# A change to a kernel

A Trainium2 kernel in Tile for eight cores. Each change is traced through the code before it is run; then its result is given, and at the end why.

## The inputs

From the reference program:

~~~python
D_MODEL = 1024
BATCH = 1
SEQ = 512
DEPTH = 2
CTX_LEN = 256
GRID_W = 64
N_MOD = 9
ATTN_WIDTH = 512
CONV_WIDTH = 256
FOURIER_WIDTH = 256
MIX_WIDTH = ATTN_WIDTH + CONV_WIDTH + FOURIER_WIDTH
N_HEADS = 4
HEAD_DIM = 64
V_DIM = 2 * HEAD_DIM
QK_WIDTH = N_HEADS * 2 * HEAD_DIM
V_WIDTH = N_HEADS * V_DIM
ATTN_IN = 2 * QK_WIDTH + V_WIDTH
CONV_IN = 2 * CONV_WIDTH
IN_WIDTH = ATTN_IN + CONV_IN + FOURIER_WIDTH
CONV_K = 31
FOURIER_GROUPS = 4
FOURIER_GDIM = FOURIER_WIDTH // FOURIER_GROUPS
D_FF = 2816
ROPE_BASE = 10000.0
ROT_AXIS = HEAD_DIM // 2
Q_BLOCK = 128
EPS = 1e-6
kernel_name = "hybrid_diffattn_conformer_fnet_macaron_dit"
~~~

The reference program's inputs, by name, type and shape, before any split over the cores:

~~~text
x: bfloat16 [1, 512, 1024]
c: bfloat16 [1, 1024]
ctx: bfloat16 [1, 256, 1024]
c_ctx: bfloat16 [1024]
w_ada: bfloat16 [2, 1024, 9216]
b_ada: bfloat16 [2, 9216]
g_ffn1: bfloat16 [2, 1024]
g_mix: bfloat16 [2, 1024]
g_ffn2: bfloat16 [2, 1024]
w_ffn1_gate: bfloat16 [2, 1024, 2816]
w_ffn1_up: bfloat16 [2, 1024, 2816]
w_ffn1_down: bfloat16 [2, 2816, 1024]
w_ffn2_gate: bfloat16 [2, 1024, 2816]
w_ffn2_up: bfloat16 [2, 1024, 2816]
w_ffn2_down: bfloat16 [2, 2816, 1024]
w_in: bfloat16 [2, 1024, 2304]
lambda_q1: bfloat16 [2, 64]
lambda_k1: bfloat16 [2, 64]
lambda_q2: bfloat16 [2, 64]
lambda_k2: bfloat16 [2, 64]
g_subln: bfloat16 [2, 128]
w_dw: bfloat16 [2, 31, 256]
b_dw: bfloat16 [2, 256]
g_conv_ln: bfloat16 [2, 256]
b_conv_ln: bfloat16 [2, 256]
w_pw: bfloat16 [2, 256, 256]
b_pw: bfloat16 [2, 256]
w_fourier: bfloat16 [2, 256, 256]
b_fourier: bfloat16 [2, 256]
w_out: bfloat16 [2, 1024, 1024]
g_final: bfloat16 [1024]
~~~

## The kernel

This version passes the check below.

~~~python
import math
import ml_dtypes
import numpy as np
import concourse.bass as bass
from concourse import mybir
BF = mybir.dt.bfloat16
F32 = mybir.dt.float32
F16 = mybir.dt.float16
F32R = mybir.dt.float32r
ACT = mybir.ActivationFunctionType
OP = mybir.AluOpType
AX = mybir.AxisListType
FFT = 2
GROUPS = [list(range(8))]
EPS = 1e-6
CORES = ("core_a", "core_b", "hbm")
NTOK = {"L": 64, "C": 32}
def input_shard_spec():
    return {
        "x": (None, CORES, None),
        "ctx": (None, CORES, None),
        "c": (None, CORES),
        "c_ctx": (CORES,),
        "w_ada": (None, CORES, None),
        "w_ffn1_gate": (None, None, CORES),
        "w_ffn1_up": (None, None, CORES),
        "w_ffn1_down": (None, CORES, None),
        "w_ffn2_gate": (None, None, CORES),
        "w_ffn2_up": (None, None, CORES),
        "w_ffn2_down": (None, CORES, None),
    }
def _bf(a):
    return np.ascontiguousarray(a.astype(np.float32).astype(ml_dtypes.bfloat16))
def _fp(a):
    return np.ascontiguousarray(a.astype(np.float32))
def _hf(a):
    return np.ascontiguousarray(a.astype(np.float16))
def _tables():
    t = {}
    n = np.arange(512)
    inv = 10000.0 ** (-np.arange(0, 32, 2, dtype=np.float64) / 32)
    ang_r = (n // 64)[:, None] * inv
    ang_c = (n % 64)[:, None] * inv
    cos = np.zeros((64, 512))
    sin = np.zeros((64, 512))
    for d in range(64):
        ang = ang_r if d < 32 else ang_c
        dd = d % 32
        cos[d] = np.cos(ang[:, dd % 16])
        sin[d] = np.sin(ang[:, dd % 16]) * (-1.0 if dd < 16 else 1.0)
    cos = np.concatenate([cos, cos])
    sin = np.concatenate([sin, sin])
    t["rope_k"] = _fp(np.stack([cos, sin], 1))
    qs = []
    for s in range(2):
        idx = np.concatenate([np.arange(o * 64 + s * 32, o * 64 + s * 32 + 32) for o in range(8)])
        qs.append(np.stack([cos[:, idx], sin[:, idx]], 1))
    t["rope_q"] = _fp(np.stack(qs))
    t["ident"] = _bf(np.eye(128))
    t["ident16"] = _hf(np.eye(128))
    for nm, size in (("L", 512), ("C", 256)):
        k = np.outer(np.arange(size), np.arange(size)) % size
        a = 2 * np.pi * k / size
        both = np.stack([np.cos(a), np.sin(a)], 1) / math.sqrt(size)
        t["dft" + nm] = _hf(both.reshape(size // 128, 128, 2, size).transpose(1, 0, 2, 3))
    dt = np.zeros((128, 4, 64))
    for r in range(4):
        for cp in range(64):
            for q in range(32):
                c = (r % 2) * 32 + q
                a = 2 * np.pi * ((c * cp) % 64) / 64
                dt[(r // 2) * 64 + cp, r, q] = math.cos(a) / 8
                dt[(r // 2) * 64 + cp, r, 32 + q] = -math.sin(a) / 8
    t["dt"] = _hf(dt)
    return t
def kernel(tc, ins, outs):
    from contextlib import ExitStack
    with ExitStack() as es:
        _Kernel(tc, ins, outs, es).run()
class _Kernel:
    def __init__(self, tc, ins, outs, es):
        self.tc, self.nc, self.ins, self.out = tc, tc.nc, ins, outs[0]
        self.const = es.enter_context(tc.sbuf_pool(name="const", bufs=1))
        self.wp = es.enter_context(tc.sbuf_pool(name="wp", bufs=1))
        self.ap = es.enter_context(tc.sbuf_pool(name="ap", bufs=1))
        self.pp = es.enter_context(tc.psum_pool(name="pp", bufs=2))
        self.ev = 0
    def st(self, pool, shape, dt, name, bufs=1, tag=None):
        return pool.tile(shape, dt, name=name, tag=tag or name, bufs=bufs)
    def ps(self, name="mm"):
        return self.pp.tile([128, 512], F32, name=name, tag=name, bufs=4 if name == "mm" else 2)
    def ps2(self):
        return self.pp.tile([128, 2, 512], F32, name="gu", tag="gu", bufs=2)
    def allgather(self, out, in_, name):
        with self.tc.collective(replica_groups=GROUPS, shared_outs=[out], sems=1, stream=name) as cc:
            (r,) = cc.sems
            inc = cc.remote_dma_broadcast_einops(out, in_, remote_sem=r, repeat="R p f -> S p R f")
            cc.wait_inc(r, inc, acquire=[out])
    def alltoall(self, out, in_, name):
        with self.tc.collective(replica_groups=GROUPS, shared_outs=[out], sems=1, stream=name) as cc:
            (r,) = cc.sems
            inc = cc.remote_dma_broadcast_einops(out, in_, remote_sem=r, rearrange="R p S f -> S p R f")
            cc.wait_inc(r, inc, acquire=[out])
    def setup(self):
        nc, ins = self.nc, self.ins
        self.pid = nc.partition_id()
        self.head = self.pid // 2
        self.half = self.pid % 2
        tab = _tables()
        self.xin = {}
        for st, nm in (("L", "x"), ("C", "ctx")):
            n = NTOK[st]
            t = self.st(self.ap, [n, 1024], BF, "xin" + st, tag="hid" + st)
            nc.sync.dma_start(out=t[:], in_=ins[nm][0])
            self.xin[st] = t
        craw = self.st(self.const, [128, 2], BF, "craw")
        nc.sync.dma_start(out=craw[:, 0:1], in_=ins["c"][0].rearrange("(p o) -> p o", o=1))
        nc.sync.dma_start(out=craw[:, 1:2], in_=ins["c_ctx"][:].rearrange("(p o) -> p o", o=1))
        self.cst = {}
        def table(name, eng):
            a = tab[name]
            t = self.st(self.const, list(a.shape), {"float32": F32, "float16": F16}.get(str(a.dtype), BF), "t_" + name)
            src = nc.inline_tensor(a, name="tab_" + name)
            eng.dma_start(out=t[:], in_=src[:])
            self.cst[name] = t
        table("ident", nc.scalar)
        self.rows, self.vec = {}, {}
        for l in range(2):
            r = self.st(self.const, [128, 128], BF, f"rows{l}")
            nc.vector.memset(r[:], 0.0)
            self.rows[l] = r
        self.vcol = {}
        pos = 0
        lay = [("b_ada", 72), ("g_ffn1", 8), ("g_mix", 8), ("g_ffn2", 8), ("g_conv_ln", 2), ("b_conv_ln", 2),
               ("b_pw", 2), ("b_dw", 2), ("b_fourier", 2), ("g_subln", 1), ("g_final", 8)]
        for nm, n in lay:
            self.vcol[nm] = pos
            for l in range(2):
                if nm == "g_final":
                    if l == 0:
                        continue
                    src = ins[nm][:]
                else:
                    src = ins[nm][l]
                nc.scalar.dma_start(out=self.rows[l][pos:pos + n, :], in_=src.rearrange("(c p) -> c p", p=128))
            pos += n
        self.ones = self.st(self.const, [128, 128], F32R, "ones")
        self.ones32 = self.st(self.const, [128, 128], F32, "ones32")
        nc.vector.memset(self.ones32[:], 1.0)
        nc.vector.tensor_copy(self.ones[:], self.ones32[:])
        self.ones16 = self.st(self.const, [128, 128], BF, "ones16")
        nc.vector.memset(self.ones16[:], 1.0)
        self.mhalf = self.st(self.const, [128, 1], F32, "mhalf")
        nc.gpsimd.memset(self.mhalf[:], -0.5)
        th = self.st(self.const, [128, 2], F32, "cth")
        nc.scalar.activation(out=th[:], in_=craw[:], func=ACT.Tanh, scale=0.5)
        nc.vector.tensor_scalar(out=th[:], in0=th[:], scalar1=0.5, scalar2=0.5, op0=OP.mult, op1=OP.add)
        self.sc = self.st(self.const, [128, 2, 2], F16, "sc")
        nc.vector.tensor_tensor(out=th[:], in0=th[:], in1=craw[:], op=OP.mult)
        nc.vector.tensor_copy(self.sc[:, 0], th[:])
        nc.vector.tensor_tensor(out=self.sc[:, 1], in0=th[:], in1=self.sc[:, 0], op=OP.subtract)
        self.res = {}
        self.xpay = {st: self.st(self.ap, [128, 8, NTOK[st]], BF, "xpay" + st, tag="h" + st) for st in ("L", "C")}
        for st in ("L", "C"):
            n = NTOK[st]
            r = self.st(self.const, [128, 8, n], F32, "res" + st)
            p = self.pp.tile([128, 8, n], BF, name="mm", tag="mm", bufs=4)
            for k in range(8):
                nc.tensor.transpose(p[:, k, :], self.xin[st][:, k * 128:(k + 1) * 128], self.cst["ident"][0:n, 0:n])
            nc.vector.tensor_copy(r[:], p[:])
            self.res[st] = r
            nc.scalar.copy(out=self.xpay[st][:], in_=p[:])
        for l in range(2):
            v = self.st(self.const, [128, 128], F32, f"vec{l}")
            p = self.pp.tile([128, 128], BF, name="mm", tag="mm", bufs=4)
            nc.tensor.transpose(p[:], self.rows[l][:], self.cst["ident"][:])
            nc.vector.tensor_copy(v[:], p[:])
            self.vec[l] = v
        self.hT = {}
        self.snd2, self.rcv2 = {}, {}
        for st in ("L", "C"):
            n = NTOK[st]
            t = self.st(self.const, [128, 8, n // 2 + n], F16, "snd2" + st)
            nc.gpsimd.memset(t[64:128], 0.0)
            self.snd2[st] = t
        self.mods = {}
        self.load_ada(0, 0)
        self.load_ffn(0, 1)
        self.load_ada(0, 1)
        self.table = table
        self.lam_setup()
    def load_ada(self, l, i):
        t = self.st(self.wp, [128, 3072], BF, "wada")
        self.nc.sync.dma_start(out=t[:], in_=self.ins["w_ada"][l, :, i * 3072:(i + 1) * 3072])
        self.wada = getattr(self, "wada", {})
        self.wada[l, i] = t
    def load_ffn(self, l, i):
        nc, ins = self.nc, self.ins
        g = self.st(self.wp, [128, 8, 352], BF, "wg", bufs=2)
        u = self.st(self.wp, [128, 8, 352], BF, "wu", bufs=2)
        d = self.st(self.wp, [128, 3, 1024], BF, "wd")
        nc.sync.dma_start(out=g[:], in_=ins[f"w_ffn{i}_gate"][l].rearrange("(k p) n -> p k n", p=128))
        nc.sync.dma_start(out=u[:], in_=ins[f"w_ffn{i}_up"][l].rearrange("(k p) n -> p k n", p=128))
        nc.sync.dma_start(out=d[:, 0:2], in_=ins[f"w_ffn{i}_down"][l, 0:256].rearrange("(k p) n -> p k n", p=128))
        nc.sync.dma_start(out=d[0:96, 2], in_=ins[f"w_ffn{i}_down"][l, 256:352])
        self.wffn = getattr(self, "wffn", {})
        self.wffn[l, i] = (g, u, d)
    def load_mix(self, l, table=None):
        nc, ins = self.nc, self.ins
        w = {}
        win = ins["w_in"][l]
        def cols(name, lo, n, dst):
            nc.sync.dma_start(out=dst, in_=win[:, lo].rearrange("(k p) n -> p k n", p=128))
        w["k"] = self.st(self.wp, [128, 8, 128], BF, "wk")
        cols("k", bass.ds(self.head * 128 + 512, 128), 128, w["k"][:])
        w["q"] = self.st(self.wp, [128, 8, 128], BF, "wq")
        cols("q", bass.ds(self.head * 128, 128), 128, w["q"][:])
        w["v"] = self.st(self.wp, [128, 8, 160], BF, "wv")
        cols("v", bass.ds(self.head * 128 + 1024, 128), 128, w["v"][:, :, 0:128])
        cols("f", bass.ds(self.pid * 32 + 2048, 32), 32, w["v"][:, :, 128:160])
        if table is not None:
            table("rope_k", nc.sync)
            table("ident16", nc.sync)
            a = _tables()["rope_q"]
            t = self.st(self.const, [128, 2, 256], F32, "t_rope_q")
            src = nc.inline_tensor(a, name="tab_rope_q")
            nc.sync.dma_start(out=t[:], in_=src[bass.ds(self.half, 1)].rearrange("o p a b -> p (o a) b"))
            self.cst["rope_q"] = t
            table("dftL", nc.sync)
            table("dftC", nc.sync)
            table("dt", nc.sync)
        w["conv"] = self.st(self.wp, [128, 8, 512], BF, "wconv")
        nc.sync.dma_start(out=w["conv"][:], in_=win[:, 1536:2048].rearrange("(k p) n -> p k n", p=128))
        w["pw"] = self.st(self.wp, [128, 2, 256], BF, "wpw")
        nc.sync.dma_start(out=w["pw"][:], in_=ins["w_pw"][l].rearrange("(k p) n -> p k n", p=128))
        w["f"] = self.st(self.wp, [128, 2, 256], BF, "wf")
        nc.sync.dma_start(out=w["f"][:], in_=ins["w_fourier"][l].rearrange("(k p) n -> p k n", p=128))
        w["dw"] = self.st(self.wp, [31, 256], BF, "wdw")
        nc.sync.dma_start(out=w["dw"][:], in_=ins["w_dw"][l])
        w["out"] = self.st(self.wp, [128, 8, 1024], BF, "wout")
        nc.sync.dma_start(out=w["out"][:], in_=ins["w_out"][l].rearrange("(k p) n -> p k n", p=128))
        self.wmix = getattr(self, "wmix", {})
        self.wmix[l] = w
    def lam_setup(self):
        nc, ins = self.nc, self.ins
        t = self.st(self.ap, [128, 4, 2, 64], BF, "lamv", tag="fft", bufs=FFT)
        for i, nm in enumerate(("lambda_q1", "lambda_k1", "lambda_q2", "lambda_k2")):
            nc.scalar.dma_start(out=t[:, i], in_=ins[nm][:, :].partition_broadcast(128))
        pr = self.st(self.ap, [128, 2, 2, 64], F32, "lamp", tag="fft", bufs=FFT)
        nc.vector.tensor_tensor(out=pr[:, 0], in0=t[:, 0], in1=t[:, 1], op=OP.mult)
        nc.vector.tensor_tensor(out=pr[:, 1], in0=t[:, 2], in1=t[:, 3], op=OP.mult)
        s = self.st(self.const, [128, 2, 2], F32, "lams")
        nc.vector.tensor_reduce(out=s[:], in_=pr[:], axis=AX.X, op=OP.add)
        nc.scalar.activation(out=s[:], in_=s[:], func=ACT.Exp)
        self.lam = self.st(self.const, [128, 2], F32, "lam")
        nc.vector.tensor_tensor(out=self.lam[:], in0=s[:, 0], in1=s[:, 1], op=OP.subtract)
        for l in range(2):
            li = 0.8 - 0.6 * math.exp(-0.3 * l)
            nc.vector.tensor_scalar(out=self.lam[:, l:l + 1], in0=self.lam[:, l:l + 1], scalar1=li, scalar2=None, op0=OP.add)
        self.lsc = self.st(self.const, [128, 2], F32, "lsc")
        nc.vector.tensor_scalar(out=self.lsc[:], in0=self.lam[:], scalar1=-1.0, scalar2=None, op0=OP.mult)
        nc.vector.tensor_tensor(out=self.lsc[:], in0=self.lsc[:], in1=self.lam[:], op=OP.max)
        nc.vector.tensor_scalar(out=self.lsc[:], in0=self.lsc[:], scalar1=1.0, scalar2=None, op0=OP.add)
        nc.vector.reciprocal(out=self.lsc[:], in_=self.lsc[:])
        nc.vector.tensor_tensor(out=self.lam[:], in0=self.lam[:], in1=self.lsc[:], op=OP.mult)
        self.leps = self.st(self.const, [128, 2], F32, "leps")
        nc.vector.tensor_tensor(out=self.leps[:], in0=self.lsc[:], in1=self.lsc[:], op=OP.mult)
        nc.vector.tensor_scalar(out=self.leps[:], in0=self.leps[:], scalar1=EPS, scalar2=None, op0=OP.mult)
    def do_mods(self, l, i):
        nc = self.nc
        w = self.wada[l, i]
        p = self.ps()
        for c in range(24):
            nc.tensor.matmul(p[:, 4 * c:4 * c + 4], lhsT=w[:, c * 128:(c + 1) * 128], rhs=self.sc[:].rearrange("p a b -> p (a b)"), start=True, stop=True)
        part = self.st(self.ap, [128, 48], F32, "modpart")
        pv = p[:, 0:96].rearrange("p (c h j) -> p c h j", h=2, j=2)
        nc.vector.tensor_copy(part[:].rearrange("p (c j) -> p c j", j=2), pv[:, :, 0, :])
        nc.vector.tensor_tensor(out=part[:].rearrange("p (c j) -> p c j", j=2), in0=part[:].rearrange("p (c j) -> p c j", j=2), in1=pv[:, :, 1, :], op=OP.add)
        allp = self.st(self.ap, [128, 8, 48], F32, "modall", tag="fft", bufs=FFT)
        self.allgather(allp[:], part[:], "M")
        m = self.st(self.const, [128, 3, 8, 2], F32, f"mod{l}{i}")
        mf = m[:].rearrange("p a b c -> p (a b c)")
        nc.vector.tensor_reduce(out=mf, in_=allp[:].rearrange("p r c -> p c r"), axis=AX.X, op=OP.add)
        bcol = self.vcol["b_ada"] + i * 24
        b = self.vec[l][:, bcol:bcol + 24]
        m2 = m[:].rearrange("p a b c -> p (a b) c")
        for j in range(2):
            nc.vector.tensor_tensor(out=m2[:, :, j], in0=m2[:, :, j], in1=b, op=OP.add)
        gcol = self.vcol[("g_ffn1", "g_mix", "g_ffn2")[i]]
        g = self.vec[l][:, gcol:gcol + 8]
        for j in range(2):
            nc.vector.scalar_tensor_tensor(out=m[:, 1, :, j], in0=m[:, 1, :, j], scalar=1.0, in1=g, op0=OP.add, op1=OP.mult)
        if i != 1:
            nc.vector.tensor_scalar(out=m[:, 2], in0=m[:, 2], scalar1=0.25, scalar2=None, op0=OP.mult)
        self.mods[l, i] = m
    def rstd(self, p, n, scale, name, eps=EPS, bufs=1):
        nc = self.nc
        v = self.st(self.ap, [128, n], F32, "rs_" + name, bufs=bufs)
        nc.vector.tensor_scalar(out=v[:], in0=p, scalar1=scale, scalar2=eps, op0=OP.mult, op1=OP.add)
        nc.gpsimd.tensor_tensor(out=v[:], in0=v[:], in1=self.mhalf[:].to_broadcast([128, n]), op=OP.pow)
        return v
    def norm_rstd(self, st):
        nc, n, res = self.nc, NTOK[st], self.res[st]
        sq = self.st(self.ap, [128, 8, n], F32R, "sq" + st)
        nc.scalar.activation(out=sq[:], in_=res[:], func=ACT.Square)
        p = self.ps()
        for k in range(8):
            nc.tensor.matmul(p[:, 0:n], lhsT=self.ones[:], rhs=sq[:, k], start=k == 0, stop=k == 7)
        return self.rstd(p[:, 0:n], n, 1.0 / 1024, "n" + st)
    def norm_gather(self, st, l, i):
        nc, n, res = self.nc, NTOK[st], self.res[st]
        m, j = self.mods[l, i], 0 if st == "L" else 1
        r = self.norm_rstd(st)
        xa = self.st(self.ap, [128, 8, n], F32, "xa" + st)
        nc.vector.tensor_tensor(out=xa[:], in0=res[:], in1=m[:, 1, :, j:j + 1].to_broadcast([128, 8, n]), op=OP.mult)
        nc.vector.tensor_tensor(out=xa[:], in0=xa[:], in1=r[:].unsqueeze(1).to_broadcast([128, 8, n]), op=OP.mult)
        split = (l, i) == (0, 1)
        hT = self.st(self.const, [128, 18 if split else 10, 8, n], F16, "hT" + st, tag="hT" + st)
        nc.gpsimd.memset(hT[:, 0], 0.0)
        nc.gpsimd.memset(hT[:, 9], 0.0)
        self.hT[st] = hT
        h = self.st(self.ap, [128, 8, n], F16, "h" + st)
        nc.vector.tensor_tensor(out=h[:], in0=xa[:], in1=m[:, 0, :, j:j + 1].to_broadcast([128, 8, n]), op=OP.add)
        self.allgather(hT[:, 1:9].rearrange("p r k t -> p r (k t)"), h[:].rearrange("p k t -> p (k t)"), st)
        if split:
            nc.vector.tensor_tensor(out=xa[:], in0=xa[:], in1=m[:, 0, :, j:j + 1].to_broadcast([128, 8, n]), op=OP.add)
            lo = self.st(self.ap, [128, 8, n], F16, "lo" + st, tag="sq" + st)
            nc.vector.tensor_tensor(out=lo[:], in0=xa[:], in1=h[:], op=OP.subtract)
            self.allgather(hT[:, 10:18].rearrange("p r k t -> p r (k t)"), lo[:].rearrange("p k t -> p (k t)"), st)
    def first_norm(self):
        nc = self.nc
        self.allx, self.alls = {}, {}
        for st in ("L", "C"):
            n = NTOK[st]
            r = self.norm_rstd(st)
            pay = self.xpay[st][:].rearrange("p k t -> p (k t)")
            np_ = 2 if st == "L" else 1
            w = 8 * n // np_
            self.allx[st] = []
            for q in range(np_):
                a = self.st(self.ap, [128, 8, w], BF, "allx" + st, tag="rcv", bufs=3)
                self.allgather(a[:], pay[:, q * w:(q + 1) * w], st)
                self.allx[st].append(a)
            rs = self.st(self.ap, [128, 8, n], F32, "alls" + st, tag="xa" + st)
            self.allgather(rs[:], r[:], st)
            self.alls[st] = rs
    def first_mod(self, st):
        nc, n = self.nc, NTOK[st]
        N = 8 * n
        m, j = self.mods[0, 0], 0 if st == "L" else 1
        hT = self.st(self.const, [128, 8, N], F32R, "hT32" + st, tag="hT" + st)
        per = 8 // len(self.allx[st])
        for k in range(8):
            src = self.allx[st][k // per][:, :, (k % per) * n:(k % per + 1) * n]
            t = self.st(self.ap, [128, N], F32, "fm" + st, tag="fft", bufs=FFT)
            nc.vector.scalar_tensor_tensor(out=t[:].rearrange("p (r t) -> p r t", r=8), in0=src, scalar=m[:, 1, k, j:j + 1], in1=self.alls[st][:], op0=OP.mult, op1=OP.mult)
            nc.scalar.activation(out=hT[:, k, :], in_=t[:], func=ACT.Identity, bias=m[:, 0, k, j:j + 1])
        self.hT32 = getattr(self, "hT32", {})
        self.hT32[st] = hT
    def cast_ffn(self):
        nc = self.nc
        g, u, d = self.wffn[0, 1]
        g32 = self.st(self.wp, [128, 8, 352], F32R, "wg32", tag="diag")
        u32 = self.st(self.wp, [128, 8, 352], F32R, "wu32", tag="wout")
        da = self.st(self.wp, [128, 2, 1024], F32R, "wd32a", tag="wconv")
        db = self.st(self.wp, [128, 1024], F32R, "wd32b", tag="ab")
        for k in range(0, 8, 4):
            nc.vector.tensor_copy(g32[:, k:k + 4], g[:, k:k + 4])
            nc.gpsimd.tensor_copy(u32[:, k:k + 4], u[:, k:k + 4])
        nc.gpsimd.tensor_copy(da[:], d[:, 0:2])
        nc.gpsimd.tensor_copy(db[0:96], d[0:96, 2])
        self.w32 = (g32, u32, [da[:, 0], da[:, 1], db[:]])
    def rhs(self, st, k):
        return self.hT[st][:, 1:9, k, :]
    def ffn(self, st, l, i):
        nc, n = self.nc, NTOK[st]
        N = 8 * n
        j = 0 if st == "L" else 1
        hi = (l, i) == (0, 1)
        if hi:
            wg, wu, wd = self.w32
            rhs = lambda k: self.hT32[st][:, k, :]
        else:
            wg, wu, wdt = self.wffn[l, i]
            wd = [wdt[:, k] for k in range(3)]
            rhs = lambda k: self.rhs(st, k)
        gate = self.mods[l, 0 if i == 1 else 2]
        hid = self.st(self.ap, [128, 3, N], F32R if hi else F16, "hid" + st)
        for m in range(3):
            mw = 128 if m < 2 else 96
            p = self.ps2()
            for k in range(8):
                nc.tensor.matmul(p[0:mw, 0, 0:N], lhsT=wg[:, k, m * 128:m * 128 + mw], rhs=rhs(k), start=k == 0, stop=k == 7)
            for k in range(8):
                nc.tensor.matmul(p[0:mw, 1, 0:N], lhsT=wu[:, k, m * 128:m * 128 + mw], rhs=rhs(k), start=k == 0, stop=k == 7)
            t = self.st(self.ap, [128, N], F32, "fft" + st, tag="fft", bufs=FFT)
            nc.scalar.activation(out=t[0:mw], in_=p[0:mw, 0, 0:N], func=ACT.Tanh, scale=0.5)
            nc.vector.scalar_tensor_tensor(out=t[0:mw], in0=t[0:mw], scalar=1.0, in1=p[0:mw, 0, 0:N], op0=OP.add, op1=OP.mult)
            nc.vector.scalar_tensor_tensor(out=hid[0:mw, m], in0=t[0:mw], scalar=0.0625, in1=p[0:mw, 1, 0:N], op0=OP.mult, op1=OP.mult)
        edt = F32 if hi else F16
        npc = (2 if hi else 1) * (2 if st == "L" else 1)
        pc = 8 // npc
        for q in range(npc):
            snd = self.st(self.ap, [128, 8, pc, n], edt, "snd", bufs=3)
            for c0 in range(pc):
                c = q * pc + c0
                p = self.ps()
                for k in range(3):
                    kw = 128 if k < 2 else 96
                    nc.tensor.matmul(p[:, 0:N], lhsT=wd[k][0:kw, c * 128:(c + 1) * 128], rhs=hid[0:kw, k], start=k == 0, stop=k == 2)
                src = p[:, 0:N].rearrange("p (s t) -> p s t", s=8)
                if c % 2 == 0:
                    nc.scalar.activation(out=snd[:, :, c0, :], in_=src, func=ACT.Copy, scale=gate[:, 2, c, j:j + 1])
                else:
                    nc.vector.tensor_scalar(out=snd[:, :, c0, :], in0=src, scalar1=gate[:, 2, c, j:j + 1], scalar2=None, op0=OP.mult)
            rcv = self.st(self.ap, [128, 8, pc * n], edt, "rcv", bufs=3)
            self.alltoall(rcv[:], snd[:].rearrange("p s c t -> p s (c t)"), st)
            nc.vector.tensor_tensor(out=rcv[:, 0:4], in0=rcv[:, 0:4], in1=rcv[:, 4:8], op=OP.add)
            nc.vector.tensor_tensor(out=rcv[:, 0:2], in0=rcv[:, 0:2], in1=rcv[:, 2:4], op=OP.add)
            r = self.res[st][:, q * pc:(q + 1) * pc].rearrange("p k t -> p (k t)")
            nc.vector.scalar_tensor_tensor(out=r, in0=rcv[:, 0], scalar=16.0, in1=r, op0=OP.mult, op1=OP.add)
            nc.vector.scalar_tensor_tensor(out=r, in0=rcv[:, 1], scalar=16.0, in1=r, op0=OP.mult, op1=OP.add)
    def mix_weights(self, l):
        nc, w = self.nc, self.wmix[l]
        p = self.pp.tile([128, 2, 32], BF, name="mm", tag="mm", bufs=4)
        for o in range(2):
            nc.tensor.transpose(p[:, o, 0:31], w["dw"][:, o * 128:(o + 1) * 128], self.cst["ident"][0:31, 0:31])
        wt = self.st(self.ap, [128, 2, 31], BF, "wdwT")
        nc.vector.tensor_scalar(out=wt[:], in0=p[:, :, 0:31], scalar1=0.5, scalar2=None, op0=OP.mult)
        dg = self.st(self.wp, [128, 2, 31, 128], BF, "diag")
        for o in range(2):
            nc.gpsimd.tensor_tensor(
                out=dg[:, o], in0=self.cst["ident"][:].unsqueeze(1).to_broadcast([128, 31, 128]),
                in1=wt[:, o].unsqueeze(2).to_broadcast([128, 31, 128]), op=OP.mult)
        w["diag"] = dg
        ab = self.st(self.wp, [64, 8, 256], F16, "ab")
        for r in range(8):
            p = self.ps()
            nc.tensor.matmul(p[0:64, 0:256], lhsT=self.cst["dt"][:, r % 4, :], rhs=w["f"][:, r // 4, :], start=True, stop=True)
            nc.scalar.copy(out=ab[:, r, :], in_=p[0:64, 0:256])
        w["ab"] = ab
        li = 0.8 - 0.6 * math.exp(-0.3 * l)
        gs = self.st(self.const, [128, 1], F32, f"gs{l}")
        gc = self.vcol["g_subln"]
        nc.vector.tensor_scalar(out=gs[:], in0=self.vec[l][:, gc:gc + 1], scalar1=1.0 - li, scalar2=None, op0=OP.mult)
        w["gs"] = gs
    def rope(self, p, n, tab, out):
        nc = self.nc
        t1 = self.st(self.ap, [128, n], F32, f"rope1{n}", tag="fft", bufs=FFT)
        t2 = self.st(self.ap, [128, n], F32, f"rope2{n}", tag="fft", bufs=FFT)
        nc.vector.stream_shuffle(out=t2[:], in_=p[:, 0:n], mask=[(i + 16) % 32 for i in range(32)])
        nc.vector.tensor_tensor(out=t1[:], in0=p[:, 0:n], in1=tab[:, 0, :], op=OP.mult)
        nc.gpsimd.tensor_tensor(out=t2[:], in0=t2[:], in1=tab[:, 1, :], op=OP.mult)
        nc.vector.tensor_tensor(out=out, in0=t1[:], in1=t2[:], op=OP.add)
    def kv(self, st, l):
        nc, n, w = self.nc, NTOK[st], self.wmix[l]
        N = 8 * n
        kt = self.st(self.ap, [128, N], F32R, "K" + st)
        parts = (1, 10) if l == 0 else (1,)
        p = self.ps()
        for k in range(8):
            for b in parts:
                nc.tensor.matmul(p[:, 0:N], lhsT=w["k"][:, k, :], rhs=self.hT[st][:, b:b + 8, k, :], start=k == 0 and b == 1, stop=k == 7 and b == parts[-1])
        if st == "L":
            self.rope(p, N, self.cst["rope_k"], kt[:])
        else:
            nc.scalar.copy(out=kt[:], in_=p[:, 0:N])
        nt = N // 128
        vx = self.st(self.ap, [128, nt, 160], F16, "V" + st)
        per = 128 // n
        for j in range(nt):
            p = self.ps()
            for k in range(8):
                for b in range(per):
                    nc.tensor.matmul(p[b * n:(b + 1) * n, 0:160], lhsT=self.hT[st][:, 1 + per * j + b, k, :], rhs=w["v"][:, k, :], start=k == 0, stop=k == 7)
            nc.vector.tensor_copy(vx[:, j], p[:, 0:160])
        return kt, vx
    def query(self, st, l):
        nc, n, w = self.nc, NTOK[st], self.wmix[l]
        n2 = n // 2
        N = 8 * n2
        qt = self.st(self.ap, [128, N], F32R, "Q" + st)
        parts = (1, 10) if l == 0 else (1,)
        p = self.ps()
        for k in range(8):
            for b in parts:
                nc.tensor.matmul(p[:, 0:N], lhsT=w["q"][:, k, :], rhs=self.hT[st][:, b:b + 8, k, bass.ds(self.half * n2, n2)], start=k == 0 and b == 1, stop=k == 7 and b == parts[-1])
        if st == "L":
            self.rope(p, N, self.cst["rope_q"], qt[:])
        else:
            nc.scalar.copy(out=qt[:], in_=p[:, 0:N])
        return qt
    def attention(self, st, l, qt, kvs):
        nc, n = self.nc, NTOK[st]
        n2 = n // 2
        nq = 8 * n2
        nk = sum(x[2] for x in kvs)
        nkt = nk // 128
        pT = self.st(self.ap, [128, nkt, nq], F16, "pT" + st, tag="hid" + st)
        for q in range(nq // 128):
            pr, zs = [], []
            for i in range(2):
                s = self.ps2()
                sf = s[:].rearrange("p a b -> p (a b)")
                lo = 0
                for kt, _, kn in kvs:
                    nc.tensor.matmul(sf[:, lo:lo + kn], lhsT=qt[64 * i:64 * i + 64, q * 128:(q + 1) * 128], rhs=kt[64 * i:64 * i + 64, :], start=True, stop=True)
                    lo += kn
                mx = self.st(self.ap, [128, 1], F32, f"mx{i}", bufs=2)
                nc.vector.tensor_reduce(out=mx[:], in_=sf[:, 0:nk], axis=AX.X, op=OP.max)
                nc.vector.tensor_scalar(out=mx[:], in0=mx[:], scalar1=-0.125, scalar2=None, op0=OP.mult)
                e = self.st(self.ap, [128, 768], F16, f"pe{i}", bufs=3, tag="pe")
                z = self.st(self.ap, [128, 1], F32, f"z{i}", bufs=2)
                nc.scalar.activation(out=e[:, 0:nk], in_=sf[:, 0:nk], func=ACT.Exp, scale=0.125, bias=mx[:], accum_out=z[:])
                nc.vector.reciprocal(out=z[:], in_=z[:])
                pr.append(e)
                zs.append(z)
            nc.vector.tensor_tensor(out=zs[0][:], in0=zs[0][:], in1=self.lsc[:, l:l + 1], op=OP.mult)
            nc.vector.tensor_tensor(out=zs[1][:], in0=zs[1][:], in1=self.lam[:, l:l + 1], op=OP.mult)
            nc.vector.tensor_scalar(out=pr[1][:, 0:nk], in0=pr[1][:, 0:nk], scalar1=zs[1][:], scalar2=None, op0=OP.mult)
            nc.vector.scalar_tensor_tensor(out=pr[0][:, 0:nk], in0=pr[0][:, 0:nk], scalar=zs[0][:], in1=pr[1][:, 0:nk], op0=OP.mult, op1=OP.subtract)
            pt = self.pp.tile([128, nkt, 128], F16, name="mm", tag="mm", bufs=4)
            for t in range(nkt):
                nc.tensor.transpose(pt[:, t, :], pr[0][:, t * 128:(t + 1) * 128], self.cst["ident16"][:])
            nc.vector.tensor_copy(pT[:, :, q * 128:(q + 1) * 128], pt[:])
        po = self.ps()
        t = 0
        for _, vx, kn in kvs:
            for jj in range(kn // 128):
                nc.tensor.matmul(po[:, 0:nq], lhsT=vx[:, jj, 0:128], rhs=pT[:, t, :], start=t == 0, stop=t == nkt - 1)
                t += 1
        sq = self.st(self.ap, [128, nq], BF, "osq" + st)
        nc.scalar.activation(out=sq[:], in_=po[:, 0:nq], func=ACT.Square)
        p2 = self.ps()
        nc.tensor.matmul(p2[:, 0:nq], lhsT=self.ones16[:], rhs=sq[:], start=True, stop=True)
        r = self.rstd(p2[:, 0:nq], nq, 1.0 / 128, "o" + st, eps=self.leps[:, l:l + 1])
        nc.vector.scalar_tensor_tensor(
            out=self.snd2[st][:, :, 0:n2], in0=po[:, 0:nq].rearrange("p (s t) -> p s t", s=8), scalar=self.wmix[l]["gs"][:],
            in1=r[:].rearrange("p (s t) -> p s t", s=8), op0=OP.mult, op1=OP.mult)
    def fourier(self, st, vx):
        nc, n = self.nc, NTOK[st]
        N = 8 * n
        tab = self.cst["dft" + st]
        p = self.ps()
        nt = N // 128
        for j in range(nt):
            for a in range(2):
                nc.tensor.matmul(p[32 * a:32 * a + 32, 0:N], lhsT=vx[:, j, 128:160], rhs=tab[:, j, a, :], start=j == 0, stop=j == nt - 1)
        nc.scalar.copy(out=self.snd2[st][0:64, :, n // 2:n // 2 + n], in_=p[0:64, 0:N].rearrange("p (s t) -> p s t", s=8))
    def conv(self, st, l):
        nc, n, w = self.nc, NTOK[st], self.wmix[l]
        W = n + 32
        hx = self.st(self.ap, [128, 8, W], F16, "hx" + st, tag="hx")
        hT = self.hT[st]
        def blk(d, lo, sz):
            return hT[:, bass.ds(self.pid + d, 1), :, lo:lo + sz].rearrange("p o k t -> p (o k) t")
        nc.vector.tensor_copy(hx[:, :, 0:16], blk(0, n - 16, 16))
        nc.vector.tensor_copy(hx[:, :, 16:16 + n], blk(1, 0, n))
        nc.vector.tensor_copy(hx[:, :, 16 + n:W], blk(2, 0, 16))
        y = self.st(self.ap, [128, 2, W], F16, "cy" + st, tag="cy")
        for o in range(2):
            pa, pg = self.ps(), self.ps()
            for k in range(8):
                nc.tensor.matmul(pa[:, 0:W], lhsT=w["conv"][:, k, o * 128:(o + 1) * 128], rhs=hx[:, k, :], start=k == 0, stop=k == 7)
            for k in range(8):
                nc.tensor.matmul(pg[:, 0:W], lhsT=w["conv"][:, k, 256 + o * 128:256 + (o + 1) * 128], rhs=hx[:, k, :], start=k == 0, stop=k == 7)
            th = self.st(self.ap, [128, W], F32, "cth" + st, tag="cth")
            nc.scalar.activation(out=th[:], in_=pg[:, 0:W], func=ACT.Tanh, scale=0.5)
            nc.vector.scalar_tensor_tensor(out=y[:, o], in0=th[:], scalar=1.0, in1=pa[:, 0:W], op0=OP.add, op1=OP.mult)
        yc = self.st(self.ap, [128, 2, n], F32, "cyc" + st, tag="cyc")
        bd = self.vcol["b_dw"]
        p = self.ps()
        for o in range(2):
            for t in range(31):
                nc.tensor.matmul(p[:, o * n:(o + 1) * n], lhsT=w["diag"][:, o, t, :], rhs=y[:, o, 1 + t:1 + t + n], start=t == 0, stop=t == 30)
            nc.vector.tensor_scalar(out=yc[:, o], in0=p[:, o * n:(o + 1) * n], scalar1=self.vec[l][:, bd + o:bd + o + 1], scalar2=None, op0=OP.add)
        mean = self.st(self.ap, [128, n], F32, "cmean", tag="cmean")
        pm = self.ps()
        for o in range(2):
            nc.tensor.matmul(pm[:, 0:n], lhsT=self.ones32[:], rhs=yc[:, o], start=o == 0, stop=o == 1)
        nc.vector.tensor_scalar(out=mean[:], in0=pm[:, 0:n], scalar1=1.0 / 256, scalar2=None, op0=OP.mult)
        nc.vector.tensor_tensor(out=yc[:], in0=yc[:], in1=mean[:].unsqueeze(1).to_broadcast([128, 2, n]), op=OP.subtract)
        sq = self.st(self.ap, [128, 2, n], F32, "csq" + st, tag="csq")
        nc.scalar.activation(out=sq[:], in_=yc[:], func=ACT.Square)
        pv = self.ps()
        for o in range(2):
            nc.tensor.matmul(pv[:, 0:n], lhsT=self.ones32[:], rhs=sq[:, o], start=o == 0, stop=o == 1)
        r = self.rstd(pv[:, 0:n], n, 1.0 / 256, "c" + st)
        nc.vector.tensor_tensor(out=yc[:], in0=yc[:], in1=r[:].unsqueeze(1).to_broadcast([128, 2, n]), op=OP.mult)
        gl, bl, bp = self.vcol["g_conv_ln"], self.vcol["b_conv_ln"], self.vcol["b_pw"]
        for o in range(2):
            nc.vector.tensor_scalar(out=yc[:, o], in0=yc[:, o], scalar1=self.vec[l][:, gl + o:gl + o + 1], scalar2=self.vec[l][:, bl + o:bl + o + 1], op0=OP.mult, op1=OP.add)
        th = self.st(self.ap, [128, 2, n], F32, "cth2" + st, tag="cth2")
        nc.scalar.activation(out=th[:], in_=yc[:], func=ACT.Tanh, scale=0.5)
        s = self.st(self.ap, [128, 2, n], F16, "cs" + st, tag="cs")
        nc.vector.scalar_tensor_tensor(out=s[:], in0=th[:], scalar=1.0, in1=yc[:], op0=OP.add, op1=OP.mult)
        cm = self.st(self.ap, [128, 2, n], F16, "cm" + st)
        for o in range(2):
            p = self.ps()
            for k in range(2):
                nc.tensor.matmul(p[:, 0:n], lhsT=w["pw"][:, k, o * 128:(o + 1) * 128], rhs=s[:, k], start=k == 0, stop=k == 1)
            nc.vector.tensor_scalar(out=cm[:, o], in0=p[:, 0:n], scalar1=0.5, scalar2=self.vec[l][:, bp + o:bp + o + 1], op0=OP.mult, op1=OP.add)
        return cm
    def mix_out(self, st, l, cm):
        nc, n, w = self.nc, NTOK[st], self.wmix[l]
        n2 = n // 2
        j = 0 if st == "L" else 1
        rcv = self.st(self.ap, [128, 8, n2 + n], F16, "rcv2" + st)
        self.alltoall(rcv[:], self.snd2[st][:], st)
        fm = self.st(self.ap, [128, 2, n], F16, "fm" + st)
        bf = self.vcol["b_fourier"]
        for o in range(2):
            p = self.ps()
            for r in range(8):
                nc.tensor.matmul(p[:, 0:n], lhsT=w["ab"][:, r, o * 128:(o + 1) * 128], rhs=rcv[0:64, r, n2:n2 + n], start=r == 0, stop=r == 7)
            nc.vector.tensor_scalar(out=fm[:, o], in0=p[:, 0:n], scalar1=self.vec[l][:, bf + o:bf + o + 1], scalar2=None, op0=OP.add)
        p = self.ps()
        pv = p[:, 0:8 * n].rearrange("p (c t) -> p c t", c=8)
        for c in range(8):
            cs = slice(c * 128, (c + 1) * 128)
            for o in range(2):
                nc.tensor.matmul(pv[:, c], lhsT=w["out"][:, 4 + o, cs], rhs=cm[:, o], start=o == 0, stop=False)
            for h in range(4):
                nc.tensor.matmul(pv[:, c], lhsT=w["out"][:, h, cs], rhs=rcv[:, 2 * h:2 * h + 2, 0:n2], start=False, stop=False)
            for o in range(2):
                nc.tensor.matmul(pv[:, c], lhsT=w["out"][:, 6 + o, cs], rhs=fm[:, o], start=False, stop=o == 1)
        g = self.mods[l, 1]
        tm = self.st(self.ap, [128, 8, n], F32, "mo" + st, tag="xa" + st)
        nc.vector.tensor_tensor(out=tm[:], in0=pv, in1=g[:, 2, :, j:j + 1].to_broadcast([128, 8, n]), op=OP.mult)
        nc.vector.tensor_tensor(out=self.res[st][:], in0=self.res[st][:], in1=tm[:], op=OP.add)
    def run(self):
        nc = self.nc
        self.setup()
        for l in range(2):
            last = l == 1
            if l == 0:
                self.first_norm()
                self.do_mods(0, 0)
                self.cast_ffn()
                for st in ("L", "C"):
                    self.first_mod(st)
                    self.ffn(st, 0, 1)
                self.load_mix(0, self.table)
                self.load_ada(0, 2)
                self.load_ffn(0, 2)
            else:
                self.do_mods(l, 0)
                for st in ("L", "C"):
                    self.norm_gather(st, l, 0)
                    self.ffn(st, l, 1)
            if l == 0:
                self.load_ada(1, 0)
                self.load_ffn(1, 1)
            else:
                self.load_ffn(1, 2)
            self.do_mods(l, 1)
            self.mix_weights(l)
            for st in ("L", "C"):
                self.norm_gather(st, l, 1)
            kL = self.kv("L", l)
            kC = self.kv("C", l)
            qL = self.query("L", l)
            self.fourier("L", kL[1])
            self.attention("L", l, qL, [(kL[0], kL[1], 512), (kC[0], kC[1], 256)])
            cm = self.conv("L", l)
            self.mix_out("L", l, cm)
            if not last:
                qC = self.query("C", l)
                self.fourier("C", kC[1])
                self.attention("C", l, qC, [(kC[0], kC[1], 256)])
                cm = self.conv("C", l)
                self.mix_out("C", l, cm)
            if l == 0:
                self.load_ada(1, 1)
                self.load_ada(1, 2)
                self.load_mix(1)
            self.do_mods(l, 2)
            for st in ("L",) if last else ("L", "C"):
                self.norm_gather(st, l, 2)
                self.ffn(st, l, 2)
        r = self.norm_rstd("L")
        y = self.st(self.ap, [128, 8, 64], F32, "fy", tag="xaL")
        nc.vector.tensor_tensor(out=y[:], in0=self.res["L"][:], in1=r[:].unsqueeze(1).to_broadcast([128, 8, 64]), op=OP.mult)
        gf = self.vcol["g_final"]
        yb = self.st(self.ap, [128, 8, 64], BF, "fyb", tag="hL")
        nc.vector.tensor_tensor(out=yb[:], in0=y[:], in1=self.vec[1][:, gf:gf + 8].unsqueeze(2).to_broadcast([128, 8, 64]), op=OP.mult)
        p = self.pp.tile([64, 1024], BF, name="mm", tag="mm", bufs=4)
        for k in range(8):
            nc.tensor.transpose(p[:, k * 128:(k + 1) * 128], yb[:, k, :], self.cst["ident"][:])
        ot = self.st(self.ap, [64, 1024], BF, "ot", tag="hidL")
        nc.vector.tensor_copy(ot[:], p[:])
        og = self.st(self.wp, [64, 8, 1024], BF, "og", tag="wout")
        self.allgather(og[:], ot[:], "L")
        nc.sync.dma_start(out=self.out[0].rearrange("(r t) f -> t r f", r=8), in_=og[:])
~~~

## The check

Each version is built for the chip and then run in the instruction-level simulator with its race detector on. The run must end, and the outputs must be finite and agree with the reference within bounds. A version can fail by a data race, a semaphore race, a deadlock, NaN or inf, wrong values, a read of memory that it has not written, or a refusal by the build. The simulator fills memory that was never written with NaN and refuses most reads of bytes that still belong to an earlier tile. Tile gives a tile its slot at its first write; tiles of one tag take their slots in the order in which the code first writes them, while other ready work may be reordered; a deadlock over slots is found when the kernel is built.

## Change 1, to the kernel above

~~~diff
--- before.py
+++ after.py
@@ -14,6 +14,11 @@
 GROUPS = [list(range(8))]
 EPS = 1e-6
 CORES = ("core_a", "core_b", "hbm")
+I32 = mybir.dt.int32
+RC0 = 0.703952253
+RC1 = 2.38924456
+RC2 = 3.0 / (RC0 * RC0)
+RK2 = (0.5 * RC0 ** 3) ** -2
 NTOK = {"L": 64, "C": 32}
 def input_shard_spec():
     return {
@@ -265,7 +270,7 @@
         nc.vector.tensor_tensor(out=self.lam[:], in0=self.lam[:], in1=self.lsc[:], op=OP.mult)
         self.leps = self.st(self.const, [128, 2], F32, "leps")
         nc.vector.tensor_tensor(out=self.leps[:], in0=self.lsc[:], in1=self.lsc[:], op=OP.mult)
-        nc.vector.tensor_scalar(out=self.leps[:], in0=self.leps[:], scalar1=EPS, scalar2=None, op0=OP.mult)
+        nc.vector.tensor_scalar(out=self.leps[:], in0=self.leps[:], scalar1=EPS * RK2, scalar2=None, op0=OP.mult)
     def do_mods(self, l, i):
         nc = self.nc
         w = self.wada[l, i]
@@ -296,8 +301,16 @@
     def rstd(self, p, n, scale, name, eps=EPS, bufs=1):
         nc = self.nc
         v = self.st(self.ap, [128, n], F32, "rs_" + name, bufs=bufs)
-        nc.vector.tensor_scalar(out=v[:], in0=p, scalar1=scale, scalar2=eps, op0=OP.mult, op1=OP.add)
-        nc.gpsimd.tensor_tensor(out=v[:], in0=v[:], in1=self.mhalf[:].to_broadcast([128, n]), op=OP.pow)
+        y = self.st(self.ap, [128, n], F32, "ry_" + name, tag=f"ry{n}", bufs=bufs)
+        u = self.st(self.ap, [128, n], F32, "ru_" + name, tag=f"ru{n}", bufs=bufs)
+        nc.vector.tensor_scalar(out=v[:], in0=p, scalar1=scale * RK2, scalar2=eps if not isinstance(eps, float) else eps * RK2, op0=OP.mult, op1=OP.add)
+        yi = y[:].bitcast(I32)
+        nc.vector.tensor_scalar(out=yi, in0=v[:].bitcast(I32), scalar1=1, scalar2=None, op0=OP.logical_shift_right)
+        nc.vector.tensor_scalar(out=yi, in0=yi, scalar1=-1.0, scalar2=float(0x5F1FFFF9), op0=OP.mult, op1=OP.add)
+        for c, o in ((RC1, y), (RC2, v)):
+            nc.vector.tensor_tensor(out=u[:], in0=y[:], in1=y[:], op=OP.mult)
+            nc.vector.tensor_tensor(out=u[:], in0=u[:], in1=v[:], op=OP.mult)
+            nc.vector.scalar_tensor_tensor(out=o[:], in0=u[:], scalar=c, in1=y[:], op0=OP.subtract, op1=OP.mult)
         return v
     def norm_rstd(self, st):
         nc, n, res = self.nc, NTOK[st], self.res[st]
@@ -316,8 +329,9 @@
         nc.vector.tensor_tensor(out=xa[:], in0=xa[:], in1=r[:].unsqueeze(1).to_broadcast([128, 8, n]), op=OP.mult)
         split = (l, i) == (0, 1)
         hT = self.st(self.const, [128, 18 if split else 10, 8, n], F16, "hT" + st, tag="hT" + st)
-        nc.gpsimd.memset(hT[:, 0], 0.0)
-        nc.gpsimd.memset(hT[:, 9], 0.0)
+        if i == 1:
+            nc.gpsimd.memset(hT[:, 0], 0.0)
+            nc.gpsimd.memset(hT[:, 9], 0.0)
         self.hT[st] = hT
         h = self.st(self.ap, [128, 8, n], F16, "h" + st)
         nc.vector.tensor_tensor(out=h[:], in0=xa[:], in1=m[:, 0, :, j:j + 1].to_broadcast([128, 8, n]), op=OP.add)
@@ -429,7 +443,7 @@
         nc.vector.tensor_scalar(out=wt[:], in0=p[:, :, 0:31], scalar1=0.5, scalar2=None, op0=OP.mult)
         dg = self.st(self.wp, [128, 2, 31, 128], BF, "diag")
         for o in range(2):
-            nc.gpsimd.tensor_tensor(
+            nc.vector.tensor_tensor(
                 out=dg[:, o], in0=self.cst["ident"][:].unsqueeze(1).to_broadcast([128, 31, 128]),
                 in1=wt[:, o].unsqueeze(2).to_broadcast([128, 31, 128]), op=OP.mult)
         w["diag"] = dg
@@ -523,20 +537,26 @@
             for t in range(nkt):
                 nc.tensor.transpose(pt[:, t, :], pr[0][:, t * 128:(t + 1) * 128], self.cst["ident16"][:])
             nc.vector.tensor_copy(pT[:, :, q * 128:(q + 1) * 128], pt[:])
+        nqt = nq // 128
         po = self.ps()
-        t = 0
-        for _, vx, kn in kvs:
-            for jj in range(kn // 128):
-                nc.tensor.matmul(po[:, 0:nq], lhsT=vx[:, jj, 0:128], rhs=pT[:, t, :], start=t == 0, stop=t == nkt - 1)
-                t += 1
-        sq = self.st(self.ap, [128, nq], BF, "osq" + st)
-        nc.scalar.activation(out=sq[:], in_=po[:, 0:nq], func=ACT.Square)
-        p2 = self.ps()
-        nc.tensor.matmul(p2[:, 0:nq], lhsT=self.ones16[:], rhs=sq[:], start=True, stop=True)
-        r = self.rstd(p2[:, 0:nq], nq, 1.0 / 128, "o" + st, eps=self.leps[:, l:l + 1])
-        nc.vector.scalar_tensor_tensor(
-            out=self.snd2[st][:, :, 0:n2], in0=po[:, 0:nq].rearrange("p (s t) -> p s t", s=8), scalar=self.wmix[l]["gs"][:],
-            in1=r[:].rearrange("p (s t) -> p s t", s=8), op0=OP.mult, op1=OP.mult)
+        pov = po[:, 0:nq].rearrange("p (q d) -> p q d", d=128)
+        ss = self.st(self.ap, [128, nqt], F32, "oss" + st)
+        sq = self.st(self.ap, [128, 128], F32, "osq")
+        for q in range(nqt):
+            t = 0
+            for _, vx, kn in kvs:
+                for jj in range(kn // 128):
+                    nc.tensor.matmul(pov[:, q], lhsT=pT[:, t, q * 128:(q + 1) * 128], rhs=vx[:, jj, 0:128], start=t == 0, stop=t == nkt - 1)
+                    t += 1
+            nc.scalar.activation(out=sq[:], in_=pov[:, q], func=ACT.Square, accum_out=ss[:, q:q + 1])
+        r = self.rstd(ss[:], nqt, 1.0 / 128, "o" + st, eps=self.leps[:, l:l + 1])
+        on = self.st(self.ap, [128, nqt, 128], F16, "on" + st)
+        pt = self.pp.tile([128, nqt, 128], F16, name="mm", tag="mm", bufs=4)
+        for q in range(nqt):
+            nc.vector.tensor_scalar(out=on[:, q], in0=pov[:, q], scalar1=r[:, q:q + 1], scalar2=None, op0=OP.mult)
+            nc.tensor.transpose(pt[:, q], on[:, q], self.cst["ident16"][:])
+        nc.vector.tensor_scalar(
+            out=self.snd2[st][:, :, 0:n2], in0=pt[:].rearrange("p q (s t) -> p (q s) t", t=n2), scalar1=self.wmix[l]["gs"][:], scalar2=None, op0=OP.mult)
     def fourier(self, st, vx):
         nc, n = self.nc, NTOK[st]
         N = 8 * n
~~~

### Trace

1. The diff, hunk by hunk.
- Constants: adds `I32`, `RC0`, `RC1`, `RC2`, `RK2`.
- `lam_setup`: `self.leps` is scaled by `EPS * RK2` instead of `EPS`.
- `rstd`: the GpSimd `pow` is replaced by VectorE bit arithmetic. New tiles are `y` (tag `ry{n}`) and `u` (tag `ru{n}`); the result stays in `v`.
- `norm_gather`: memsets of `hT[:, 0]` and `hT[:, 9]` happen only for `i == 1`.
- `mix_weights`: the `dg` product moves from GpSimd to VectorE.
- `attention`: the value product yields [query, d] in `pov`. The sum of squares uses `accum_out` into `ss`, and `on` is transposed into a new `pt` under tag `mm`. `p2` goes.

2. Does the new `rstd` algebra give x^-1/2? Let X = RK2·x', where x' = scale·p + eps; both terms are scaled, since the float branch gives `eps * RK2` and the AP branch uses the already scaled `leps`. The seed is y0 ≈ X^-1/2.
- First trip, `(RC1, y)`: u = y0²·X, then y = (u − RC1)·y0. The known step is RC0·y0·(RC1 − X·y0²), so y1 ≈ −X^-1/2 / RC0, a negative number.
- Second trip, `(RC2, v)`: u = y1²·X ≈ 1/RC0², then v = (u − 3/RC0²)·y1 ≈ (−2/RC0²)(−X^-1/2/RC0) = (2/RC0³)·X^-1/2.
- X^-1/2 = RK2^-1/2·x'^-1/2 = 0.5·RC0³·x'^-1/2, so v = x'^-1/2. The signs cancel and the scale closes.

3. Is the integer seed accurate enough? `logical_shift_right` works on int32 in and out, which the Trainium skill calls raw-bit mode and exact on the 32-bit lane. The following `mult` by −1.0 and `add` run in fp32 and are exact only below 2^24.
- Shifted bits are near 0x20000000 (about 5.4e8), so conversion to fp32 loses at most about 32 units. The result is near 1.06e9 and rounds by at most 32 or 64.
- The constant 0x5F1FFFF9 itself rounds to 0x5F200000.
- An error of about 100 units in a 2^23 mantissa is near 1e-5 relative. The step after it leaves some 7e-4, and the Newton step squares that to below 1e-6.
- All results stay positive and below 2^31, so the int32 write does not saturate.

4. Are the operands and in-place writes safe? `y` is first written through `yi`, a bitcast view of the same tile, before `y[:]` is read as F32. `u` is written before it is read. In the first trip `out=o` is `y` and `in1=y`: the same elements at the same addresses, so no shifted overlap arises. In the second trip `v` is written after `u` has consumed it. The dependent VectorE instructions need waits, which Tile places from the tile accesses. Only the first instruction may have a PSUM input, and just one. All tiles start at partition 0, so no quadrant mismatch arises.

5. Can the shared tags deadlock? `ry64` serves `nL` and `cL`; `ry32` serves `nC` and `cC`; `ry2` and `ry1` serve attention. `y` and `u` die inside `rstd`, and each holder needs only its own input and VectorE to finish. `v` keeps its per-name tag, as before. No cycle forms.

6. Are the unwritten `hT` edge blocks ever read? For `i` = 0 or 2, only `ffn` reads, through `self.hT[st][:, 1:9, k, :]`. `conv` reads blocks pid..pid+2, that is 0..9, but follows `norm_gather(st, l, 1)`, where both memsets remain. `kv` and `query` read blocks 1..8, and for l=0 also 10..17, which the second gather fills.
The first write for `i` = 0, 2 is now the collective with `shared_outs=[out]`. `rcv` and `modall` are also first written by such collectives, so readiness goes through the same call. `acquire=[out]` orders the local reads.

7. Is `dg` legal on VectorE? Two SBUF bf16 inputs with broadcast steps and a bf16 SBUF output of [128, 31, 128] all start at partition 0. The written extents are the same as before. It closes.

8. Are the attention shapes right? For L: n2=32, nq=256, nqt=2, nk=768, nkt=6.
- q=0, t=0: lhsT `pT[:, 0, 0:128]` is [key, query], and rhs `vx[:, 0, 0:128]` is [key, d]; the output `pov[:, 0]` is [query, d].
- t runs 0..3 over the L keys and 4..5 over the C keys, with `stop` at 5. For q=1 the columns are 128:256 and t restarts at 0.
- For C: nq=128, nqt=1, nkt=2, `stop` at t=1.
Both operands are F16. `po` uses 1 KiB of one bank.

9. Does the `start` of q=1 damage q=0? By the Trainium skill's PSUM page, `first_mm` clears bits over the bank and keeps data. Group q=0 has completed its six matmuls, and nothing accumulates there later. The readers `pov[:, 0]` therefore still see the finished data.
The ScalarE Square of q=0 shares a bank with the q=1 matmuls; could they collide? Tile serializes two engines on the same bank within a tensor, so the pair is ordered.

10. Are the statistics and the scalars on the right axis? The old code summed over partitions d with `ones16`; the new one sums over free d for each query. `ss[:, q:q+1]` is written for q=0 and q=1 before `rstd(ss[:], nqt, ...)`, so every column is written. `osq` is only written, twice, on ScalarE.
`leps` now falls on query partitions: it derives from `partition_broadcast(128)` vectors, so every partition holds the same value. `r[:, q:q+1]` is a [128,1] F32 scalar per query. `gs` is per d, and is applied after the transpose, where partitions are d again.

11. Does the final layout match `snd2`? `pt[:, q]` is [d, query], F16 in and F16 out, the required transpose dtype.
`query` orders columns as (r, t) with t=n2. For L, tile q=0 holds s=0..3 and q=1 holds s=4..7, and `p q (s t) -> p (q s) t` gives 2·4=8 destinations of 32. The steps merge, since 4·32=128. For C it is 1·8 of 16. The output view `snd2[:, :, 0:n2]` is [128, 8, n2], equal in shape. The 128 columns of each transpose are unit step and even, so narrow writes land correctly.
Normalized values are bounded by about 11.3 in F16, so no overflow occurs.

12. Slots and space. `po` and the final `pt` are live together under `mm`, which has four slots; `rstd` allocates no PSUM, so `pt` waits only on earlier readers. SBUF adds about 2.3 KB per partition (`on`, `osq`, `ry`, `ru`, `oss`) and drops about the same (`osqL`, `osqC` and the 256- and 128-wide `rs_o` tiles). Growth is negligible.

13. Removed parts: the GpSimd `pow` and the `p2` matmul held no hand-written waits. `mhalf` and `ones16` remain written and unread, which is harmless.

14. Weighing: no certain fault was found. The riskiest new access is the int32 view of `y` and its fp32 arithmetic; the line `(RC2, v)` closes it by the Newton correction. The second riskiest is the shared bank in `pov`, closed by completed groups and bank-level ordering. A residual doubt is whether the builder accepts the mixed shift and immediate forms. The forecast is a pass.

Verdict before the run: it passes the check (chance of passing: 86 in 100).

### Result

The version passed the check.

## Why change 1 passed

A near version produced NaN or inf:

~~~text
concourse.bass_interp.WorkerFailure: Worker process crashed during simulation: 1 (exit code 1), 2 (exit code 1), 3 (exit code 1), 4 (exit code 1), 5 (exit code 1), 6 (exit code 1), 7 (exit code 1), 8 (exit code 1)
Worker 1 raised bass_rust.NonfiniteError: hidL_1863 has 7 nonfinite elements, 0.01068115234375%
(The other workers' errors are in this exception's `raised`, and on stderr.)
~~~

From that version to this one:

~~~diff
--- before.py
+++ after.py
@@ -19,5 +19,5 @@
 RC1 = 2.38924456
 RC2 = 3.0 / (RC0 * RC0)
-RK2 = (0.5 * RC0 ** 3) ** 2
+RK2 = (0.5 * RC0 ** 3) ** -2
 NTOK = {"L": 64, "C": 32}
 def input_shard_spec():
~~~

The likeliest place to break is the scale bookkeeping of the new `rstd`. With X = RK2·x', the two loop trips give v = (2/RC0³)·X^-1/2. That equals x'^-1/2 only if RK2^-1/2 = 0.5·RC0³, about 0.1744, so RK2 must be about 32.9. `RK2 = (0.5 * RC0 ** 3) ** -2` is what keeps it right. The same factor multiplies `scale`, the float `eps` and `self.leps`. The rule comes from the code's own algebra.

The near version used `** 2`, so RK2 was about 0.0304 and every rstd came out about 32.9 times too large. Normalized inputs then grow by that factor, and `hid` multiplies a gate by an up projection, so it can grow by about 1080. In every FFN but the first, `hid` is F16. The message's 7 elements at 0.01068% make 65536, which is one [128, 512] slice of `hidL`. Likely those few products overflowed F16; the message does not name the instruction.

The changed `attention` also holds: each `pov[:, q]` group is finished before the next `start`, and the query scalar `r` and the d scalar `gs` are each applied while their axis lies on partitions.

On a chip. No chip run of this version is shown, and a pass in the simulator leaves that open.

The trace in hindsight. The forecast was right. Step 2 decided it: it carries RK2 through both trips to v = x'^-1/2, which is the relation that the near version breaks. Recounting gives 0.1744 for 0.5·RC0³. At X = 1 the seed is 0.875, and the first trip's result, about −1.4207, times RC0 is about 1.0001 in magnitude, within step 3's 7e-4. Step 12's sums come to 2304 bytes dropped and, with small tiles padded to 32 bytes, 2304 added. The pass settles step 14's doubt whether the builder accepts the int32 shift and the immediate forms, and it bears out step 6 in the simulator: the unwritten edge blocks of `hT` are not read. Step 14 credits `(RC2, v)` with closing the seed's error; the scale itself rests on the `RK2` line that step 2 checked.

To carry over. When a library power is replaced by a bit-seeded root with folded constants, carry the prescale through every correction step to the final factor, check the sign of its exponent, and check that each epsilon takes the same prescale.
